# A change to a kernel

A Trainium2 kernel in raw Bass for eight cores. Each change is traced through the code before it is run; then its result is given, and at the end why.

## The inputs

From the reference program:

~~~python
D_MODEL = 2048
BATCH = 4
SEQ = 2048
DEPTH = 1
D_MIX = D_MODEL
ATTN_WIDTH = D_MIX // 2
GMLP_WIDTH = D_MIX - ATTN_WIDTH
ATTN_HEAD_DIM = 128
N_ATTN_HEADS = ATTN_WIDTH // ATTN_HEAD_DIM
DIFF_HALF = ATTN_HEAD_DIM // 2
ROPE_DIM = DIFF_HALF // 4
ROPE_THETA = 500000.0
N_GMLP_HEADS = 8
GMLP_HEAD_DIM = GMLP_WIDTH // N_GMLP_HEADS
CHUNK = 128
Q_BLOCK = 128
QK_WIDTH = N_ATTN_HEADS * 2 * DIFF_HALF
IN_WIDTH = 2 * QK_WIDTH + ATTN_WIDTH + 2 * GMLP_WIDTH
D_FF = 5632
CONV_WIDTH = 3
PLE_DIM = 256
EPS = 1e-6
kernel_name = "hybrid_diffattn_gmlp_convffn_encoder"
def setup_inputs(seed: int = 0) -> dict:
    key = jax.random.key(seed)
    ks = jax.random.split(key, 24)
    f32 = jnp.float32
    nrm = lambda k, shape, s: jax.random.normal(k, shape, f32) * s
    gain = lambda k, shape: 1.0 + 0.05 * jax.random.normal(k, shape, f32)
    L = DEPTH
    x = jax.random.normal(ks[0], (BATCH, SEQ, D_MODEL), f32)
    p = jax.random.normal(ks[1], (DEPTH, BATCH, SEQ, PLE_DIM), f32)
    positions = jnp.broadcast_to(jnp.arange(SEQ, dtype=jnp.int32), (BATCH, SEQ))
    return {
        "x": x,
        "p": p,
        "positions": positions,
        "g_mix": gain(ks[2], (L, D_MODEL)),
        "w_in": nrm(ks[3], (L, D_MODEL, IN_WIDTH), D_MODEL ** -0.5),
        "lambda_q1": nrm(ks[4], (L, DIFF_HALF), 0.1),
        "lambda_k1": nrm(ks[5], (L, DIFF_HALF), 0.1),
        "lambda_q2": nrm(ks[6], (L, DIFF_HALF), 0.1),
        "lambda_k2": nrm(ks[7], (L, DIFF_HALF), 0.1),
        "g_subln": gain(ks[8], (L, ATTN_HEAD_DIM)),
        "gmlp_ln_g": gain(ks[9], (L, GMLP_WIDTH)),
        "gmlp_ln_b": nrm(ks[10], (L, GMLP_WIDTH), 0.02),
        "w_spatial": nrm(ks[11], (L, N_GMLP_HEADS, CHUNK, CHUNK), CHUNK ** -0.5),
        "b_spatial": gain(ks[12], (L, N_GMLP_HEADS, CHUNK)),
        "w_out": nrm(ks[13], (L, D_MIX, D_MODEL), D_MIX ** -0.5),
        "g_ffn": gain(ks[14], (L, D_MODEL)),
        "w_up": nrm(ks[15], (L, D_MODEL, 2 * D_FF), D_MODEL ** -0.5),
        "conv_w": nrm(ks[16], (L, CONV_WIDTH, 2 * D_FF), CONV_WIDTH ** -0.5),
        "conv_b": nrm(ks[17], (L, 2 * D_FF), 0.02),
        "w_down": nrm(ks[18], (L, D_FF, D_MODEL), D_FF ** -0.5),
        "g_ple": gain(ks[19], (L, D_MODEL)),
        "w_ple_gate": nrm(ks[20], (L, D_MODEL, D_MODEL), D_MODEL ** -0.5),
        "w_ple_up": nrm(ks[21], (L, PLE_DIM, D_MODEL), PLE_DIM ** -0.5),
        "g_final": gain(ks[22], (D_MODEL,)),
    }
~~~

## The kernel

This version passes the check below. Parts that the changes do not touch are left out, as marked.

~~~python
import itertools
import math
from contextlib import ExitStack
import numpy as np
import concourse.bass as bass
import concourse.mybir as mybir
from concourse.bass_utils import run_bass_kernel_spmd
F32 = mybir.dt.float32
BF16 = mybir.dt.bfloat16
I32 = mybir.dt.int32
AF = mybir.ActivationFunctionType
ALU = mybir.AluOpType
# ... lines 13 to 19 left out
NB = 342
BLK = ((0, 342), (342, 342), (684, 342))
NT = 1026
# ... lines 23 to 27 left out
    def mark(self, key=None, by=1):
        self.n += by
        if key is not None:
            assert key not in self.value, key
            self.value[key] = self.n
        return self.sem, by
    def at(self, key):
        return self.sem, 1 if self.known is None else self.known[key]
# ... lines 36 to 38 left out
def build(known):
# ... lines 40 to 69 left out
    with ExitStack() as es:
        big = es.enter_context(nc.sbuf_tensor("big", [128, TOTAL], F32))
        ps = es.enter_context(nc.psum_tensor("ps", [128, 8, 512], F32))
        sigs = {}
        def sig(name):
            s = Sig(es.enter_context(nc.semaphore(name)), None if known is None else known["sig"][name])
            sigs[name] = s
            return s
# ... lines 78 to 109 left out
        ZR = carve(4128)
        ZRO = carve(4128)
        ZS = carve(3 * 2080)
# ... lines 113 to 128 left out
        xga = V(Z1, BF16, 16, 1152)
# ... lines 130 to 132 left out
        qT = V(Z4, BF16, 8, 1040)
        mixA = qT
# ... lines 135 to 141 left out
        rown = V(ZR, F32, 1032)
        roth = V(ZRO, F32, 1024)
        KS = [V(ZS + i * 2080, BF16, 1040) for i in range(3)]
        KB = [V(ZS + i * 1040, BF16, 512) for i in range(6)]
# ... lines 146 to 195 left out
        WK, WV, WKR, WQ, WO, WFF = 0, 6, 14, 28, 40, 88
# ... lines 197 to 203 left out
        for g, (p0, n) in enumerate(GROUPS):
# ... lines 205 to 207 left out
            stages.append(("down", g))
        WUP, WDN = {}, {}
        for kind, p in stages:
            if kind == "up":
                WUP[p] = len(wsrc)
                wsrc += [wup_d[p], wup_d[44 + p]]
            else:
                WDN[p] = len(wsrc)
                p0, n = GROUPS[p]
                wsrc += [wdn_d[j, :, p0:p0 + n, :] for j in range(16)]
        WG = len(wsrc)
        wsrc += [wg_d[t] for t in range(16)]
        NWT = len(wsrc)
        MID = (0, 6, 1, 2, 7, 3, 4, 8, 5, 0, 9, 6, 1, 10, 2, 7, 11, 3, 4, 12, 8, 5, 0, 9, 6)
        def wslot(n):
            if n < 60:
                return n % 6
            if n < 85:
                return MID[n - 60]
            return (n - 84) % 6 if n < WG + 6 else n - WG
        WOFF = [ZW + i * 4096 for i in range(6)] + [Z3 + i * 4096 for i in range(8)] + [Z4 + 20480 + i * 4096 for i in range(2)]
        def wt(n, a=16, b=128):
            return V(WOFF[wslot(n)], BF16, a, b)
        w_in = [sig("weight_slot%d" % i) for i in range(16)]
        w_done = {}
        x_in = [sig("x_slot%d" % i) for i in range(8)]
        c_in = {n: sig("const_" + n) for n in ("gcols", "invf", "lamv", "gsub", "lncols", "cw", "wsT", "bias", "pT", "wpu", "sel", "planes")}
        pos_in = sig("positions")
        kb_out = [sig("k_piece%d_moved" % i) for i in range(6)]
        ks_out = [sig("q_piece%d_moved" % i) for i in range(3)]
        h_in = [sig("residual%d" % i) for i in range(8)]
        hh_in = [sig("residual_halo%d" % i) for i in range(2)]
        y_out = [sig("y_stored%d" % i) for i in range(4)]
        y_tail = [sig("y_last_stored%d" % i) for i in range(2)]
        pe_k = sig("pe_keys_and_norms")
        pe_v = sig("pe_values")
        pe_g = sig("pe_gating_and_queries")
        pe_s = sig("pe_scores")
        pe_o = sig("pe_attention_sums")
        pe_w = sig("pe_output_projection")
        pe_u = sig("pe_up")
        pe_d = sig("pe_down")
        pe_p = sig("pe_gate")
        a_x = sig("act_x")
        a_t = sig("act_tables")
        a_g = sig("act_gating")
        a_e = sig("act_exp")
        a_n = sig("act_attention_norms")
        a_h = sig("act_residual")
        a_f = sig("act_ffn")
        a_p = sig("act_gate")
        d_c = sig("dve_constants")
        d_x = sig("dve_x_and_keys")
        d_t = sig("dve_tables")
        d_g = sig("dve_gating_and_queries")
        d_n = sig("dve_attention")
        d_m = sig("dve_mixing")
        d_h = sig("dve_residual")
        d_f = sig("dve_ffn")
        d_p = sig("dve_gate")
        p_x = sig("pool_x")
        p_f = sig("pool_ffn")
        p_g = sig("pool_gate")
        def used(n, s, key):
            w_done[n] = (s, key)
        XB = ((xgb, 0, roth, 8), (xgb, 1, roth, 12), (xga, 0, rown, 0), (xga, 1, rown, 4))
        x_src = [xo_d[bk, i] for bk in range(2) for i in range(8)] + [xa_d[bk, i] for bk in range(2) for i in range(8)]
        x_src += [xh_d[i] for i in range(2)]
        MORE = {0: (0, 1, 2, 3), 2: (4,), 3: (5,), 4: (6,), 5: (7,)}
# ... lines 277 to 291 stand in the diff
        LAG = 4
        def behind(s):
            u, hs = s // 32, s % 32
            if hs == 4 and u >= 2:
                return [("sub", u - 2)]
            if hs in (14, 15) and u >= 1:
                return [("row", u - 1, hs - 14)]
            return []
        ring = [i for s in range(NSTEP) for i in [("e", s)] + behind(s)]
        ring += [("sub", 22), ("row", 23, 0), ("row", 23, 1), ("sub", 23)]
        ring_bank = {item: i % 4 for i, item in enumerate(ring)}
        ring_before = {item: ring[i - 4] for i, item in enumerate(ring) if i >= 4}
        assert ring_bank["sub", 22] == 0
        SPATIAL = {24: 0, 8 * 32 + 8: 15}
        SPATIAL.update({32 * u + 8 + 16 * i: 2 * u - 1 + i for u in range(1, 8) for i in range(2)})
        SPATIAL_HALO = 8 * 32 + 20
        FILL = (0, 0, 0, 1, 1, 1, 2, 1, 1, 1, 2, 1, 1, 1, 2, 1)
        proj = [(b, j, n) for b in range(2) for j in range(16) for n in range(16)]
        fills = {}
        at_ = 0
        for s_ in range(9 * 32 + 6, NSTEP + 3):
            n = FILL[(s_ - 3) % 16]
            fills[s_] = proj[at_:at_ + n]
            at_ += n
        assert at_ % 16 == 0 and at_ + 32 == len(proj), at_
        rest = [proj[at_:at_ + 16], proj[at_ + 16:at_ + 32]]
        flush = {}
# ... lines 319 to 336 left out
        def tensor_program(pe):
            def mm(out, lhsT, rhs, start, stop):
                return pe.matmul(out, lhsT=lhsT, rhs=rhs, start=start, stop=stop)
            def weight(n):
                pe.wait_ge(*w_in[wslot(n)].at(n))
            def key_tile(t, blk, b):
# ... lines 343 to 346 left out
                for kc in range(16):
                    if t == 2 and kc % 2 == 0:
                        pe.wait_ge(*a_x.at(("copy", blk, kc // 2)))
                    elif t == 2:
                        pe.wait_ge(*p_x.at(8 * blk + kc // 2))
                    m = mm(ps[:, b, :], wt(w)[:, kc, :], xg[:, kc, c0:c0 + 512], kc == 0, kc == 15)
                m.then_inc(*pe_k.mark(("k", t, blk)))
                if blk == 3:
                    used(w, pe_k, ("k", t, blk))
            def norm_sums(key, acc, n, tiles, b):
                mm(ps[:, b, 0:n], onesf, acc[:, 0:n], True, True).then_inc(*pe_k.mark(("row", key)))
                for t in range(tiles):
                    m = mm(ps[:, b + 1, t:t + 1], acc[:, t * 128:(t + 1) * 128], onesf[:, 0:1], True, True)
# ... lines 360 to 382 left out
            def value_mm(n, b, kc, half):
                i = n % 16
                xg, t = (xgb, i) if i < 8 else (xga, i - 8)
                return mm(ps[:, b, :], xg[:, kc, t * 128:(t + 1) * 128], wt(WV + 4 * half + kc // 4, 4, 512)[:, kc % 4, :], kc == 0, kc == 15)
# ... lines 387 to 391 left out
            for n in range(12):
                b = value_bank(n)
                for kc in range(16):
                    if n == 0 and kc % 4 == 0:
                        weight(WV + kc // 4)
                    m = value_mm(n, b, kc, 0)
                m.then_inc(*pe_v.mark(("v", n)))
                value_side(n)
            for sx in range(4):
                for n in range(12, 16):
                    if sx == 0:
                        value_bank(n)
                    for kc in range(4 * sx, 4 * sx + 4):
                        m = value_mm(n, VBANK[n % 6], kc, 0)
                    if sx == 3:
                        m.then_inc(*pe_v.mark(("v", n)))
                        value_side(n)
                    elif n == 15:
                        m.then_inc(*pe_v.mark(("slice", sx)))
                used(WV + sx, pe_v, ("slice", sx) if sx < 3 else ("v", 15))
            for n in range(16, 32):
                b = value_bank(n)
                for kc in range(16):
                    if n == 16 and kc % 4 == 0:
                        weight(WV + 4 + kc // 4)
                    m = value_mm(n, b, kc, 1)
                m.then_inc(*pe_v.mark(("v", n)))
                value_side(n)
            for sx in range(4):
                used(WV + 4 + sx, pe_v, ("v", 31))
            for blk in range(4):
                for t in range(2):
                    b = 2 * (blk % 3) + t
                    if blk == 3:
                        pe.wait_ge(*d_x.at(("cos", 0)))
                    elif b < 4:
                        pe.wait_ge(*a_x.at(("v", vbank_before(32, b))))
# ... lines 429 to 448 stand in the diff
                    n = 9 * half + t
                    b = 6 + n % 2
                    if n < 2:
                        pe.wait_ge(*a_x.at(("v", vbank_before(32, b))))
                    else:
                        pe.wait_ge(*a_g.at(("v", n - 2)))
                    for kc in range(16):
                        if t == 0 and kc % 4 == 0:
                            weight(w + kc // 4)
# ... lines 458 to 464 stand in the diff
                                *pe_g.mark(("wsum", i)))
                for sx in range(4):
                    used(w + sx, pe_g, ("v", 9 * half + 8))
            for t in range(4):
                gate_rows(t)
# ... lines 470 to 476 stand in the diff
                    pe.wait_ge(*d_g.at("rot_s"))
                elif t == 3:
# ... lines 479 to 490 stand in the diff
                    pe.wait_ge(*a_n.at(("ln",) + before[1:]))
                else:
                    pe.wait_ge(*a_n.at(("rm_ln", before[1])))
            def scores(s):
                (b, hh), kt, c = units[s // 32], s % 32 // 2, s % 2
                if s % 32 == 0:
                    pe.wait_ge(*d_n.at(("qz", s // 32)))
                if s == 0:
                    for i in range(6):
                        pe.wait_ge(*kb_out[i].at("all"))
                ring_free(("e", s))
                mm(ps[:, ring_bank["e", s], 0:NB], kT[:, hh, kt * 128:(kt + 1) * 128], qz[s // 32 % 2][:, c, :], True, True).then_inc(*pe_s.mark(s))
            def weighted(s):
                (b, hh), kt, c, u = units[s // 32], s % 32 // 2, s % 2, s // 32
                pe.wait_ge(*a_e.at(s))
# ... lines 506 to 512 stand in the diff
            def row_sums(u, half):
                if half == 0:
                    if u:
                        pe.wait_ge(*d_n.at(("s3", u - 1)))
                    else:
                        pe.wait_ge(*a_g.at(("v", 16)))
                for w in range(16):
                    g = w % 4
                    m = mm(ps[32 * g:32 * g + 32, 6, 0:NB], onesb[:, 0:32], Pb[(16 * u + 8 * half + w // 2) % NP][:, w % 2, :],
                           half == 0 and w < 4, half == 1 and w >= 12)
                m.then_inc(*pe_o.mark(("sum", 2 * u + half)))
            bank7 = [(a_g, ("v", 17))]
            def spatial(n):
                grp, hh = n // 8, n % 8
                pe.wait_ge(*bank7[0][0].at(bank7[0][1]))
                if n == 0:
                    pe.wait_ge(*d_g.at(("vn", 8)))
                for i in range(4):
                    m = mm(ps[:, 7, i * 128:(i + 1) * 128], gel[:, 4 * grp + i, hh * 128:(hh + 1) * 128], wsTb[:, hh, :], True, True)
                m.then_inc(*pe_o.mark(("sp", n)))
                bank7[0] = (d_m, ("sp", n))
            def spatial_halo():
                pe.wait_ge(*bank7[0][0].at(bank7[0][1]))
                for hh in range(8):
                    m = mm(ps[:, 7, 2 * hh:2 * hh + 2], gel[:, 8, hh * 128:(hh + 1) * 128], wsTb[:, hh, 0:2], True, True)
                m.then_inc(*pe_o.mark("sp_halo"))
                bank7[0] = (d_m, "sp_halo")
            def sub_norm(u):
                ring_free(("sub", u))
                pe.wait_ge(*d_n.at(("sq3", u)))
                for n in range(3):
                    m = mm(ps[:, ring_bank["sub", u], 0:NB], onesb, SP3[n], n == 0, n == 2)
                m.then_inc(*pe_o.mark(("sub", u)))
            def row_sum(u, c):
# ... lines 547 to 550 left out
                mm(ps[:, ring_bank["row", u, c], 0:NB], selw[:, c, :], RP[2], True, True).then_inc(*pe_o.mark(("row", u, c)))
            def project(b, j, n):
                kc = (n + 8) % 16
# ... lines 554 to 562 left out
                if j == 0 and n >= 8:
                    pe.wait_ge(*d_n.at(("out", 8 * b + kc)))
                src = mixA if kc < 8 else mixG
                m = mm(ps[:, bk, 0:NB], wt(w)[:, kc, :], src[:, kc % 8, b * NB:(b + 1) * NB], n == 0, n == 15)
                if n == 15:
                    m.then_inc(*pe_w.mark((b, j)))
                    used(w, pe_w, (b, j))
                    if bk == 7:
                        bank7[0] = (d_h, (b, j))
            for s in range(NSTEP + LAG):
# ... lines 573 to 592 left out
                for item in behind(s):
                    if item[0] == "sub":
                        sub_norm(item[1])
                    else:
                        row_sum(item[1], item[2])
            def last_tile(m_, n0, n1):
# ... lines 599 to 614 left out
                for n in range(n0, n1):
                    kc = (n + 8) % 16
# ... lines 617 to 620 left out
                    src = mixA if kc < 8 else mixG
                    m = mm(ps[:, bk, 0:NB], wt(w)[:, kc, :], src[:, kc % 8, 2 * NB:NT], n == 0, n == 15)
                if n1 == 16:
                    m.then_inc(*pe_w.mark((2, m_)))
                    used(w, pe_w, (2, m_))
# ... lines 626 to 641 left out
            def up_tile(f, w):
                weight(w)
                bs = TB[f % 2]
# ... lines 645 to 651 left out
                for bi, (x0, n) in enumerate(BLK):
                    for i, kc in enumerate(OJ):
                        if f == 0 and bi == 0:
                            if kc in (13, 14):
                                pe.wait_ge(*d_h.at(("hg", kc)))
                            pe.wait_ge(*a_h.at(("hg", kc)))
                        m = mm(ps[:, bs[bi], 0:n], wt(w)[:, kc, :], hg[:, kc, x0:x0 + n], i == 0, i == 15)
                m.then_inc(*pe_u.mark(f))
                used(w, pe_u, f)
                if f == 0:
                    for b in range(3):
# ... lines 663 to 667 left out
                        mm(ps[:, 6 + b % 2, 0:NB], onesf, acc, True, True).then_inc(*pe_u.mark(("ss", b)))
            f = 0
            dn = 0
            for kind, p in stages:
# ... lines 672 to 677 left out
                else:
                    p0, n = GROUPS[p]
                    for j in range(16):
# ... lines 681 to 690 left out
                        for i in range(n - held):
                            if j == 0:
                                pe.wait_ge(*d_f.at(("act", p0 + i)))
                            for bk in range(2):
                                m = mm(ps[:, bs[bk], :], wt(w, n, 128)[:, i, :], actb[(p0 + i) % 31][:, bk * 512:(bk + 1) * 512], i == 0, i == n - 1)
                        if held and j == 1:
                            pe.wait_ge(*d_f.at(("act", p0 + n - 1)))
                            for d in (dn - 1, dn):
                                for bk in range(2):
                                    m = mm(ps[:, DB[d % 4][bk], :], wt(WDN[p] + d - dn + 1, n, 128)[:, n - 1, :],
                                           actb[(p0 + n - 1) % 31][:, bk * 512:(bk + 1) * 512], False, True)
                                m.then_inc(*pe_d.mark(d))
                                used(WDN[p] + d - dn + 1, pe_d, d)
                        elif not held:
                            m.then_inc(*pe_d.mark(dn))
                            used(w, pe_d, dn)
                        dn += 1
            def norm_sum(bk, again, b):
                c0, n = GB[bk]
                mm(ps[:, b, 0:n], onesf, hac3[:, c0:c0 + n], True, True).then_inc(*pe_p.mark(("ss", bk, again)))
            for bk, (c0, n) in enumerate(GB):
                for j in range(16):
# ... lines 713 to 726 left out
                    for kc in range(16):
                        if g == 0:
                            pe.wait_ge(*a_f.at(("xp", kc)))
                        m = mm(ps[:, ga, 0:n], wt(WG + j)[:, kc, :], xp[:, kc, c0:c0 + n], kc == 0, kc == 15)
# ... lines 731 to 747 left out
                    for kc in range(2):
                        m = mm(ps[:, pb, 0:n], wpu[:, kc, j * 128:(j + 1) * 128], pTb[:, kc, c0:c0 + n], kc == 0, kc == 1)
# ... lines 750 to 753 left out
            mm(ps[:, 0, 0:n], onesf, hac3[:, c0:c0 + n], True, False)
            pe.wait_ge(*a_p.at(("sq", 46)))
            mm(ps[:, 0, 0:n], onesf, sqc[0][:, 0:n], False, False)
            pe.wait_ge(*a_p.at(("sq", 47)))
            mm(ps[:, 0, 0:n], onesf, sqc[1][:, 0:n], False, True).then_inc(*pe_p.mark("last"))
        def scalar_program(ac):
# ... lines 760 to 779 left out
            def norm(key, dst, n, tile, tiles):
                ac.wait_ge(*d_x.at(("row", key)))
                act(dst, dst, AF.Ln).then_inc(*a_x.mark(("row_ln", key)))
                ac.wait_ge(*a_x.at(("row_ln", key)))
                act(dst, dst, AF.Exp, scale=-0.5).then_inc(*a_x.mark(("row", key)))
# ... lines 785 to 806 left out
            def value_side(n):
                for what, which in side_steps(n):
# ... lines 809 to 812 left out
                    elif what == "norm":
                        norm("halo", rown[:, 1024:1026], 2, 16, 1)
# ... lines 815 to 828 left out
                act(Vt[:, T, half * 512:(half + 1) * 512], ps[:, VBANK[n % 6], :], AF.Copy, scale=rtok[:, T:T + 1]).then_inc(
                    *a_x.mark(("v", n)))
                value_side(n)
            def gate_values(half):
                for t in range(9):
                    n = 9 * half + t
                    T = t if t < 8 else 16
                    ac.wait_ge(*pe_g.at(("v", n)))
                    if n == 8:
                        ac.wait_ge(*a_x.at(("col", "halo")))
                    act(gel[:, t, half * 512:(half + 1) * 512], ps[:, 6 + n % 2, :], AF.Gelu, scale=rtok[:, T:T + 1]).then_inc(
                        *a_g.mark(("v", n)))
            def gate_rows(t):
                ac.wait_ge(*d_g.at(("u", t)))
                act(uT[:, t, 0:NT], ut[t % 2][:, 0:NT], AF.Gelu).then_inc(*a_g.mark(("u", t)))
            for t in range(4):
                gate_rows(t)
            gate_values(0)
            for t in range(4, 8):
                gate_rows(t)
            ac.wait_ge(*d_g.at(("rot", 2, 1)))
            for c in range(2):
                dst, src = placed(qT, KS[1], 56, c, 0, NT)
                ac.dma_start(out=dst, in_=src).then_inc(*ks_out[1].mark(("q", 1) if c else None, 16))
            gate_values(1)
            def gate_rstd():
                ac.wait_ge(*d_g.at("mr"))
# ... lines 856 to 867 stand in the diff
                act(LA, LA, AF.Exp, scale=-1.0).then_inc(*a_n.mark(("inv", u)))
            def sub_log(u):
                if u == 0:
                    ac.wait_ge(*d_c.at("ones"))
                ac.wait_ge(*pe_o.at(("sub", u)))
                act(RM, ps[:, ring_bank["sub", u], 0:NB], AF.Ln, scale=1.0 / 128, bias=epsc).then_inc(*a_n.mark(("rm_ln", u)))
            def sub_rstd(u):
                ac.wait_ge(*a_n.at(("rm_ln", u)))
                act(RM, RM, AF.Exp, scale=-0.5).then_inc(*a_n.mark(("rm", u)))
            hsq_last = [None]
            def square(b, j):
                hd = h[:, j, b * NB:(b + 1) * NB]
                ac.wait_ge(*d_h.at((b, j)))
                if j == 0:
                    act(hacc[:, b * NB:(b + 1) * NB], hd, AF.Square).then_inc(*a_h.mark(("sq", b, j)))
                else:
                    if hsq_last[0]:
                        ac.wait_ge(*d_h.at(("sq",) + hsq_last[0]))
                    act(hsq, hd, AF.Square).then_inc(*a_h.mark(("sq", b, j)))
                    hsq_last[0] = (b, j)
            for s in range(NSTEP):
                u, hs, k = s // 32, s % 32, s // 2
                ac.wait_ge(*pe_s.at(s))
# ... lines 891 to 901 stand in the diff
                    else:
                        row_log(item[1], item[2])
                if u >= 2 and hs == 6:
                    sub_rstd(u - 2)
                if u >= 1 and hs == 16:
                    row_inverse(u - 1)
                if s in flush:
                    square(*flush[s])
            sub_log(22)
            sub_rstd(22)
            row_log(23, 0)
            row_log(23, 1)
            row_inverse(23)
            def mlp_rows(j):
                ac.wait_ge(*d_h.at((1, j)))
                act(hg[:, j, 0:2 * NB], h[:, j, 0:2 * NB], AF.Copy, scale=gcols[:, 1, j:j + 1]).then_inc(*a_h.mark(("hg0", j)))
            for j in OJ[:5]:
                mlp_rows(j)
            sub_log(23)
            sub_rstd(23)
            for b, j in flush_end:
                square(b, j)
            for m_ in range(16):
                j = OJ[m_]
                hd = h[:, j, 2 * NB:NT]
                ac.wait_ge(*d_h.at((2, m_)))
# ... lines 928 to 938 left out
            for kind, p in stages:
                if kind == "up":
                    for sel in range(2):
# ... lines 942 to 953 left out
                        act(ta[sel], hf[sel][:, 1:1025], AF.Identity, scale=cw[:, blk, 1:2], bias=cw[:, blk, 3:4]).then_inc(*a_f.mark(("mid", f)))
# ... lines 955 to 1018 left out
        def vector_program(ve):
            def tt(out, a, b, op):
                return ve.tensor_tensor(out=out, in0=a, in1=b, op=op)
# ... lines 1022 to 1044 left out
            def norm(key, dst, n, tile, tiles, b):
                ve.wait_ge(*pe_k.at(("row", key)))
                ts2(dst, ps[:, b, 0:n], 1.0 / D, EPS, ALU.mult, ALU.add).then_inc(*d_x.mark(("row", key)))
# ... lines 1048 to 1088 left out
            def halo(i):
                a = ACC[1]
                ve.wait_ge(*x_in[i].at(32 + i))
                tt(xga[:, 8 * i:8 * i + 8, 1024:1152], XS[i].rearrange("p (a b) -> p a b", a=8),
# ... lines 1093 to 1101 left out
            def table_step(what, which):
# ... lines 1103 to 1144 left out
                elif step == "H":
# ... lines 1146 to 1148 left out
                    tt(tab, tab, (roth, rown)[which][:, 0:n], ALU.mult).then_inc(*d_t.mark(key))
            for n in range(32):
                for what, which in side_steps(n):
                    if what == "halo":
                        halo(which)
                    elif what == "norm":
                        norm("halo", rown[:, 1024:1026], 2, 16, 1, 4)
                    elif what not in ("pos", "G0", "G1"):
                        table_step(what, which)
            for blk in range(4):
                bk = XB[blk][1]
                c, sn = (TO if blk < 2 else (TC, TS))
                c, sn = c[:, bk * 512:bk * 512 + 512], sn[:, bk * 512:bk * 512 + 512]
                b1 = 2 * (blk % 3)
                ve.wait_ge(*pe_k.at(("k", 0, blk)))
                if blk:
                    ve.wait_ge(*d_x.at(("rope", blk - 1, 1)))
                else:
                    ve.wait_ge(*pe_k.at(("col", "halo")))
                    ve.wait_ge(*d_t.at((1, "H1")))
                tt(RT[0], ps[:, b1, :], c, ALU.mult).then_inc(*d_x.mark())
                tt(RT[1], ps[:, b1, :], sn, ALU.mult).then_inc(*d_x.mark())
                ve.wait_ge(*pe_k.at(("k", 1, blk)))
                tt(RT[2], ps[:, b1 + 1, :], sn, ALU.mult).then_inc(*d_x.mark(("sin", blk)))
                tt(RT[3], ps[:, b1 + 1, :], c, ALU.mult).then_inc(*d_x.mark(("cos", blk)))
                i = k_slot()
                ve.wait_ge(*d_x.at(("sin", blk)))
                tt(KB[i], RT[0], RT[2], ALU.subtract).then_inc(*d_x.mark(("rope", blk, 0)))
                i = k_slot()
# ... lines 1178 to 1184 stand in the diff
                tt(b3(ut[t % 2]), ps[:, b:b + 3, 0:NB], b3(rown), ALU.mult).then_inc(*d_g.mark(("u", t)))
            def gate_stats(n):
                half, t = n // 9, n % 9
                ve.wait_ge(*a_g.at(("v", n)))
                ve.bn_stats(out=bnst[:, t, half, :], in_=gel[:, t, half * 512:(half + 1) * 512]).then_inc(*d_g.mark(("stats", n)))
                if half == 1:
                    ve.wait_ge(*d_g.at(("stats", n)))
                    ve.bn_aggr(out=bnmv[:, t, :], in_=bnst[:, t, :, :].rearrange("p a b -> p (a b)")).then_inc(*d_g.mark(("mean", t)))
            for t in range(4):
                gate_rows(t)
            for n in range(9):
                gate_stats(n)
            for t in range(4, 8):
                gate_rows(t)
            ve.wait_ge(*pe_g.at(("q", 0)))
            ve.wait_ge(*a_g.at(("u", 7)))
            tt(b3(ut[0]), ps[:, 0:3, 0:NB], b3(TC), ALU.mult).then_inc(*d_g.mark("rot_c"))
            tt(b3(ut[1]), ps[:, 0:3, 0:NB], b3(TS), ALU.mult).then_inc(*d_g.mark("rot_s"))
            ve.wait_ge(*pe_g.at(("q", 1)))
            for i in range(6):
                ve.wait_ge(*kb_out[i].at("all"))
            for bi, (x0, n) in enumerate(BLK):
                if bi:
                    ve.wait_ge(*d_g.at(("rot", bi - 1, 1)))
                tt(RQ[0], ps[:, 3 + bi, 0:NB], TS[:, x0:x0 + n], ALU.mult).then_inc(*d_g.mark(("sin", bi)))
                ve.wait_ge(*d_g.at(("sin", bi)))
                tt(KS[0][:, x0:x0 + n], ut[0][:, x0:x0 + n], RQ[0], ALU.subtract).then_inc(*d_g.mark(("rot", bi, 0)))
                tt(RQ[1], ps[:, 3 + bi, 0:NB], TC[:, x0:x0 + n], ALU.mult).then_inc(*d_g.mark(("cos", bi)))
                ve.wait_ge(*d_g.at(("cos", bi)))
                tt(KS[1][:, x0:x0 + n], RQ[1], ut[1][:, x0:x0 + n], ALU.add).then_inc(*d_g.mark(("rot", bi, 1)))
            def query_pad(u):
                b, hh = units[u]
                if u >= 2:
# ... lines 1218 to 1230 stand in the diff
                        ve.memset(qz[i], 0.0).then_inc(*d_g.mark(("zero", i)))
                s = (2, 0, 1, 2, 0, 1)[t - 2]
                b = TB[t % 2][0]
                ve.wait_ge(*pe_g.at(("q", t)))
                if t >= 3:
                    ve.wait_ge(*ks_out[s].at(("q", (0, 1, 2, 3, 4)[t - 3])))
                tt(b3(KS[s]), ps[:, b:b + 3, 0:NB], b3(rown), ALU.mult).then_inc(*d_g.mark(("q", t)))
            gate_stats(9)
            ve.wait_ge(*c_in["lncols"].at(0))
            ve.wait_ge(*c_in["bias"].at(0))
            for hh in range(8):
                if hh % 4 == 0:
# ... lines 1243 to 1255 stand in the diff
            def split_rows(u):
                src = ps[:, 6, 0:NB]
                ve.wait_ge(*pe_o.at(("sum", 2 * u + 1)))
                if u:
                    ve.wait_ge(*pe_o.at(("row", u - 1, 1)))
                else:
                    ve.wait_ge(*c_in["planes"].at(0))
                copy(RP[0], src).then_inc(*d_n.mark(("s3a", u)))
                ve.wait_ge(*d_n.at(("s3a", u)))
                stt(RS, RP[0], planes[:, 0:1], src, ALU.mult, ALU.add).then_inc(*d_n.mark(("s3b", u)))
                ve.wait_ge(*d_n.at(("s3b", u)))
                copy(RP[1], RS).then_inc(*d_n.mark(("s3c", u)))
                ve.wait_ge(*d_n.at(("s3c", u)))
                stt(RP[2], RP[1], planes[:, 1:2], RS, ALU.mult, ALU.add).then_inc(*d_n.mark(("s3", u)))
            def spatial(n):
                grp, hh = n // 8, n % 8
                sx = SPT[n % 2]
                ve.wait_ge(*pe_o.at(("sp", n)))
                if n >= 2:
                    ve.wait_ge(*d_m.at(("mix", n - 2)))
                else:
                    ve.wait_ge(*d_g.at("rot_s"))
                stt(sx.rearrange("p (a b) -> p a b", a=4), ps[:, 7, :].rearrange("p (a b) -> p a b", a=4), lncols[:, 0, hh:hh + 1],
                    biash[:, hh, :].unsqueeze(1).broadcast_to([128, 4, 128]), ALU.mult, ALU.add).then_inc(*d_m.mark(("sp", n)))
                dst = mixG[:, hh, grp * 512:(grp + 1) * 512]
                ve.wait_ge(*d_m.at(("sp", n)))
                tt(dst, dst, sx, ALU.mult).then_inc(*d_m.mark(("mix", n)))
# ... lines 1283 to 1335 left out
            for s in range(NSTEP + LAG):
# ... lines 1337 to 1352 left out
                if u < 23 and hs == 13:
                    query_pad(u + 1)
# ... lines 1355 to 1394 left out
            for kind, p in stages:
                if kind == "up":
                    for sel in range(2):
                        b = TB[f % 2][0]
# ... lines 1399 to 1484 left out
        def gpsimd_program(pl):
            def weight(n):
                src, s = wsrc[n], wslot(n)
# ... lines 1488 to 1495 left out
                dst = V(WOFF[s], BF16, 2048) if len(src.shape) == 2 else V(WOFF[s], BF16, src.shape[1], 128)
                pl.dma_start(out=dst, in_=src).then_inc(*w_in[s].mark(n, 16))
# ... lines 1498 to 1546 left out
        def sync_program(sp):
            def const(name, out, in_):
                sp.dma_start(out=out, in_=in_).then_inc(*c_in[name].mark(0, 16))
            def x_piece(p):
                if p >= 8:
                    sp.wait_ge(*a_x.at(("sq", (p - 8) // 8, (p - 8) % 8)))
                    sp.wait_ge(*p_x.at(p - 8))
                if p < 34:
                    sp.dma_start(out=XS[p % 8], in_=x_src[p]).then_inc(*x_in[p % 8].mark(p, 16))
            kb_n = [0]
            def move_keys(r0, blk, key):
                i = kb_n[0] % 6
                col = (1024 if blk < 2 else 0) + XB[blk][1] * 512
                sp.wait_ge(*d_x.at(key))
                for c in range(2):
                    dst, src = placed(kT, KB[i], r0, c, col, 512)
                    sp.dma_start(out=dst, in_=src).then_inc(*kb_out[i].mark(kb_n[0] if c else None, 16))
# ... lines 1564 to 1573 left out
                x_piece(8 + i)
            for blk in range(4):
                if blk < 3:
                    for i in range(4):
                        if 8 * blk + 12 + i < 34:
                            x_piece(8 * blk + 12 + i)
                if blk == 3:
                    const("lncols", lncols, lncols_d)
                    const("cw", cw, cw_d)
                    const("planes", planes, planes_d)
                for t in range(2, 8):
                    move_keys(8 * t - 16, blk, ("rest", t, blk))
                    if blk < 3 and t < 6 and 8 * blk + 14 + t < 34:
                        x_piece(8 * blk + 14 + t)
            sp.wait_ge(*a_x.at(("sq", 3, 7)))
            sp.wait_ge(*p_x.at(31))
            sp.dma_start(out=posi[:, 0:1024], in_=pos_d[0]).then_inc(*pos_in.mark(0, 16))
            sp.wait_ge(*d_t.at((0, "pos")))
            sp.dma_start(out=posi[:, 0:NT], in_=pos_d[1]).then_inc(*pos_in.mark(1, 16))
            for blk in range(4):
                for which in range(2):
                    move_keys(48 + 8 * which, blk, ("rope", blk, which))
            sp.wait_ge(*pe_k.at(("k", 1, 1)))
            const("bias", biash, bsb_d)
            def move_queries(s, r0, t):
                for c in range(2):
                    dst, src = placed(qT, KS[s], r0, c, 0, NT)
# ... lines 1601 to 1609 stand in the diff
                sp.dma_start(out=h[:, 2 * i:2 * i + 2, 512:684], in_=src_h[1][i][:, :, 0:172]).then_inc(*h_in[i].mark("first", 16))
            def residual_last(i):
                sp.wait_ge(*h_in[i].at("first"))
                sp.dma_start(out=h[:, 2 * i:2 * i + 2, 684:1024], in_=src_h[1][i][:, :, 172:512]).then_inc(*h_in[i].mark("last", 16))
            def residual_halo(i):
                src = xh_d[i].rearrange("p (a b) -> p a b", a=8)[:, :, 0:2]
                sp.dma_start(out=h[:, 8 * i:8 * i + 8, 1024:1026], in_=src).then_inc(*hh_in[i].mark("tail", 16))
            for u in range(1, 17):
                if 5 <= u <= 8:
                    continue
                sp.wait_ge(*a_e.at(32 * u + 12))
                if u <= 4:
                    residual_first(u - 1)
                elif u <= 12:
                    if u == 9:
                        sp.wait_ge(*d_m.at("sp_halo"))
                    residual_first(u - 5)
                else:
                    residual_last(u - 9)
            residual_halo(1)
            sp.wait_ge(*pe_o.at(("sum", 47)))
            residual_last(0)
            residual_last(1)
            sp.wait_ge(*pe_o.at(("sub", 23)))
            residual_last(2)
            residual_last(3)
            residual_halo(0)
            for g in list(range(32)) + list(range(32, 48, 2)):
                bk, j = g // 16, g % 16
                c0, n = GB[bk]
                sp.wait_ge(*(p_g if g in POOL_LAST else d_p).at(("y", g)))
                sp.dma_start(out=y_d[j, :, c0:c0 + n], in_=h[:, j, c0:c0 + n]).then_inc(*y_out[j % 4].mark(g, 16))
            for i in range(4):
                sp.wait_ge(*y_out[i].at(44 + i if i % 2 == 0 else 28 + i))
            for i in range(2):
                sp.wait_ge(*y_tail[i].at(45 + 2 * i))
# ... lines 1646 to 1736 left out
~~~

## The check

Each version is built for the chip and then run in the instruction-level simulator with its race detector on. The run must end, and the outputs must be finite and agree with the reference within bounds. A version can fail by a data race, a semaphore race, a deadlock, NaN or inf, wrong values, a read of memory that it has not written, or a refusal by the build. The simulator fills memory that was never written with NaN and refuses most reads of bytes that still belong to an earlier tile.

## Change 1, to the kernel above

~~~diff
--- before.py
+++ after.py
@@ -277,15 +277,17 @@
         SQN = [(b, i) for b in range(4) for i in range(1, 8)]
         VBANK = (6, 7, 0, 1, 2, 3)
         TB = ((0, 1, 2), (3, 4, 5))
+        def ubanks(t):
+            return TB[(t + 1) % 2] if t < 4 else TB[t % 2]
         units = [(b, hh) for b in range(3) for hh in range(8)]
         TABLE = ["pos", "ang"] + [s + str(i) for i in range(2) for s in "ABCDEFGH"]
         side = [("halo", 0), ("halo", 1)] + [(s, 0) for s in TABLE] + [("norm", 0)] + [(s, 1) for s in TABLE]
         def side_steps(n):
             a = sum(1 + (i + 1) % 2 for i in range(n))
             return side[a:] if n == 31 else side[a:a + 1 + (n + 1) % 2]
-        def placed(dst, src, r0, c, x0, n):
+        def placed(dst, src, r0, c, x0, n, s0=0):
             d0 = 64 * c + r0
-            return dst[d0:d0 + 8, :, x0:x0 + n], src[64 * c:64 * c + 64, 0:n]
+            return dst[d0:d0 + 8, :, x0:x0 + n], src[64 * c:64 * c + 64, s0:s0 + n]
         def vbank_before(n, b):
             return max((m for m in range(n) if VBANK[m % 6] == b), default=None)
         NSTEP = 32 * 24
@@ -429,20 +431,25 @@
                     else:
                         pe.wait_ge(*d_x.at(("col", "halo")))
                     key_tile(t, blk, b)
-            def own_tile(w, t, name):
+            def own_tile(w, t, name, banks):
                 weight(w)
                 for bi, (x0, n) in enumerate(BLK):
                     for kc in range(16):
-                        m = mm(ps[:, TB[t % 2][bi], 0:n], wt(w)[:, kc, :], xga[:, kc, x0:x0 + n], kc == 0, kc == 15)
-                m.then_inc(*pe_g.mark((name, t)))
-                used(w, pe_g, (name, t))
+                        m = mm(ps[:, banks[bi], 0:n], wt(w)[:, kc, :], xga[:, kc, x0:x0 + n], kc == 0, kc == 15)
+                    if (name, t) == ("q", 7):
+                        m.then_inc(*pe_g.mark((name, t, bi)))
+                if (name, t) == ("q", 7):
+                    used(w, pe_g, (name, t, 2))
+                else:
+                    m.then_inc(*pe_g.mark((name, t)))
+                    used(w, pe_g, (name, t))
             pe.wait_ge(*d_x.at(("halo_x", 1)))
             def gate_rows(t):
                 if t >= 2:
-                    pe.wait_ge(*d_g.at(("u", t - 2)))
+                    pe.wait_ge(*d_g.at(("u", 3 if t == 4 else t - 2)))
                 else:
-                    pe.wait_ge(*d_x.at(("cos", 3 - t)))
-                own_tile((16, 24)[t // 4] + t % 4, t, "u")
+                    pe.wait_ge(*d_x.at(("cos", 2 + t)))
+                own_tile((16, 24)[t // 4] + t % 4, t, "u", ubanks(t))
             def gate_values(half):
                 w = (20, 36)[half]
                 for t in range(9):
@@ -458,7 +465,7 @@
                         m = mm(ps[:, b, :], xga[:, kc, t * 128:(t + 1) * 128], wt(w + kc // 4, 4, 512)[:, kc % 4, :], kc == 0, kc == 15)
                     m.then_inc(*pe_g.mark(("v", n)))
                     if n == 9:
-                        pe.wait_ge(*d_g.at(("q", 7)))
+                        pe.wait_ge(*d_g.at(("q", 5)))
                         pe.wait_ge(*c_in["wsT"].at(0))
                         for i in range(2):
                             mm(ps[:, 4 + i, :], onesb, wsTb[:, 4 * i:4 * i + 4, :].rearrange("p a b -> p (a b)"), True, True).then_inc(
@@ -470,7 +477,7 @@
             gate_values(0)
             for t in range(4, 8):
                 gate_rows(t)
-            for t in range(8):
+            for t in range(7):
                 if t < 2:
                     pe.wait_ge(*d_g.at(("u", 6 + t)))
                 elif t == 2:
@@ -479,12 +486,14 @@
                     pe.wait_ge(*d_g.at(("rot", 2, 1)))
                 else:
                     pe.wait_ge(*d_g.at(("q", t - 2)))
-                own_tile(WQ + t, t, "q")
+                own_tile(WQ + t, t, "q", TB[t % 2])
             gate_values(1)
+            pe.wait_ge(*d_g.at(("bias", 7)))
+            own_tile(WQ + 7, 7, "q", TB[1])
             def ring_free(item):
                 before = ring_before.get(item)
                 if before is None:
-                    pe.wait_ge(*d_g.at(("q", 6 if ring_bank[item] < 3 else 7)))
+                    pe.wait_ge(*d_g.at(("q", 6) if ring_bank[item] < 3 else ("q", 7, 0)))
                 elif before[0] == "e":
                     pe.wait_ge(*a_e.at(before[1]))
                 elif before[0] == "row":
@@ -506,7 +515,7 @@
                 if kt == 0 and u:
                     pe.wait_ge(*d_n.at(("xo", u - 1, c)))
                 elif kt == 0:
-                    pe.wait_ge(*d_g.at(("bias", 7)))
+                    pe.wait_ge(*d_g.at(("q", 7, 1 + c)))
                 m = mm(ps[:, 4 + c, 0:NB], Vt[:, kt, hh * 128:(hh + 1) * 128], Pb[s // 2 % NP][:, c, :], kt == 0, kt == 15)
                 if kt == 15:
                     m.then_inc(*pe_o.mark(("o", u, c)))
@@ -856,12 +865,13 @@
                 act(mr, mr, AF.Ln).then_inc(*a_g.mark("mr_ln"))
                 ac.wait_ge(*a_g.at("mr_ln"))
                 act(mr, mr, AF.Exp, scale=-0.5).then_inc(*a_g.mark("mr"))
+            gate_rstd()
             def row_log(u, c):
                 ac.wait_ge(*pe_o.at(("row", u, c)))
                 if u:
                     ac.wait_ge(*d_n.at(("o", u - 1)))
                 else:
-                    ac.wait_ge(*d_g.at(("q", 7)))
+                    ac.wait_ge(*d_g.at(("q", 7, 2)))
                 act(LA[:, c, :], ps[:, ring_bank["row", u, c], 0:NB], AF.Ln).then_inc(*a_n.mark(("ln", u, c)))
             def row_inverse(u):
                 ac.wait_ge(*a_n.at(("ln", u, 1)))
@@ -891,11 +901,9 @@
                 if s % 2 == 0 and k >= NP and k % 8 == NP % 8:
                     ac.wait_ge(*pe_o.at(("sum", (k - NP) // 8)))
                 elif s == 22:
-                    ac.wait_ge(*ks_out[1].at(("q", 7)))
+                    ac.wait_ge(*ks_out[1].at(("q", 7, 2)))
                     ac.wait_ge(*ks_out[2].at(("q", 5)))
                 act(Pb[k % NP][:, s % 2, :], ps[:, ring_bank["e", s], 0:NB], AF.Exp, scale=0.125).then_inc(*a_e.mark(s))
-                if s == 7:
-                    gate_rstd()
                 for item in behind(s):
                     if item[0] == "sub":
                         sub_log(item[1])
@@ -1178,7 +1186,7 @@
                 ve.wait_ge(*d_x.at(("cos", blk)))
                 tt(KB[i], RT[3], RT[1], ALU.add).then_inc(*d_x.mark(("rope", blk, 1)))
             def gate_rows(t):
-                b = TB[t % 2][0]
+                b = ubanks(t)[0]
                 ve.wait_ge(*pe_g.at(("u", t)))
                 if t >= 2:
                     ve.wait_ge(*a_g.at(("u", t - 2)))
@@ -1218,13 +1226,15 @@
                     ve.wait_ge(*pe_s.at(32 * (u - 1) - 1))
                 if u == 0:
                     for t in (5, 6, 7):
-                        ve.wait_ge(*ks_out[(2, 0, 1)[t - 5]].at(("q", t)))
+                        ve.wait_ge(*ks_out[(2, 0, 1)[t - 5]].at(("q", t) if t < 7 else ("q", 7, 0)))
+                if u == 1:
+                    ve.wait_ge(*ks_out[1].at(("q", 7, 2)))
                 if u < 2:
                     ve.wait_ge(*d_g.at(("zero", u)))
                 for c in range(2):
                     copy(qz[u % 2][64 * c:64 * c + 64, c, :], qT[64 * c:64 * c + 64, hh, b * NB:(b + 1) * NB]).then_inc(
                         *d_n.mark(("qz", u) if c else None))
-            for t in range(2, 8):
+            for t in range(2, 7):
                 if t == 3:
                     ve.wait_ge(*d_g.at(("rot", 2, 1)))
                     for i in range(2):
@@ -1243,13 +1253,17 @@
                     ve.wait_ge(*pe_g.at(("wsum", hh // 4)))
                 stt(biash[:, hh, :], ps[:, 4 + hh // 4, hh % 4 * 128:hh % 4 * 128 + 128], lncols[:, 1, hh:hh + 1], biash[:, hh, :],
                     ALU.mult, ALU.add).then_inc(*d_g.mark(("bias", hh)))
-            for n in range(10, 16):
-                gate_stats(n)
-            query_pad(0)
-            for n in range(16, 18):
+            for n in range(10, 18):
                 gate_stats(n)
             ve.wait_ge(*d_g.at(("mean", 8)))
             ts(mr, bnmv[:, :, 1], EPS, ALU.add).then_inc(*d_g.mark("mr"))
+            for bi, (x0, n) in enumerate(BLK):
+                if bi == 2:
+                    query_pad(0)
+                ve.wait_ge(*pe_g.at(("q", 7, bi)))
+                if bi == 0:
+                    ve.wait_ge(*ks_out[1].at(("q", 4)))
+                tt(KS[1][:, x0:x0 + n], ps[:, 3 + bi, 0:NB], rown[:, x0:x0 + n], ALU.mult).then_inc(*d_g.mark(("q", 7, bi)))
             ve.wait_ge(*a_g.at("mr"))
             for i in range(9):
                 ts2(gel[:, i, :], gel[:, i, :], bnmv[:, i, 0:1], mr[:, i:i + 1], ALU.subtract, ALU.mult).then_inc(*d_g.mark(("vn", i)))
@@ -1601,9 +1615,14 @@
                     sp.dma_start(out=dst, in_=src).then_inc(*ks_out[s].mark(("q", t) if c else None, 16))
             sp.wait_ge(*d_g.at(("rot", 2, 0)))
             move_queries(0, 48, 0)
-            for t in range(2, 8):
+            for t in range(2, 7):
                 sp.wait_ge(*d_g.at(("q", t)))
                 move_queries((2, 0, 1, 2, 0, 1)[t - 2], 8 * t - 16, t)
+            for bi, (x0, n) in enumerate(BLK):
+                sp.wait_ge(*d_g.at(("q", 7, bi)))
+                for c in range(2):
+                    dst, src = placed(qT, KS[1], 40, c, x0, n, x0)
+                    sp.dma_start(out=dst, in_=src).then_inc(*ks_out[1].mark(("q", 7, bi) if c else None, 16))
             src_h = [[xa_d[bk, i].rearrange("p (a b) -> p a b", a=2) for i in range(8)] for bk in range(2)]
             def residual_first(i):
                 sp.dma_start(out=h[:, 2 * i:2 * i + 2, 0:512], in_=src_h[0][i]).then_inc(*h_in[i].mark(None, 16))
~~~

### Trace

1. Hunks in order.
 - `ubanks` is new: u tiles 0 to 3 swap bank triples. `placed` gains a source column `s0`.
 - `own_tile` takes `banks`; tile q7 marks `pe_g` once per block.
 - PE `gate_rows` waits change: `("u", 3)` at t=4, `cos` 2+t at t=0 and 1.
 - The `wsum` matmuls at n=9 wait for q5 rather than q7.
 - The PE q loop stops at 6; q7 is issued after `gate_values(1)`, behind `("bias", 7)`, in banks 3 to 5.
 - `ring_free` and `weighted` wait for pieces of q7.
 - `gate_rstd` moves ahead of the exp loop; `row_log(0)` waits for `("q", 7, 2)`; exp s=22 waits for `ks_out[1]` at `("q", 7, 2)`.
 - DVE: `ubanks`; `query_pad` waits for `("q", 7, 0)`, and at u=1 for `("q", 7, 2)`; q7 is done in three blocks with `query_pad(0)` ahead of the third.
 - Sync: three pairs of DMAs from KS[1], all on `ks_out[1]`.

2. Banks of the u tiles. t=0 takes (3,4,5), t=1 (0,1,2), t=2 (3,4,5), t=3 (0,1,2), t=4 (0,1,2), t=5 (3,4,5), t=6 (0,1,2), t=7 (3,4,5). Does each wait cover its last reader? Rotary keys used b1 = 2*(blk%3): blk 1 in 2,3; blk 2 in 4,5; blk 3 in 0,1. t=0 waits for `cos` 2, which on DVE's in-order counter also covers `cos` 1, hence banks 3,4,5. t=1 waits for `cos` 3, covering 0,1 and bank 2. t=2 and 3 wait for u0 and u1. t=4 waits for u3, the reader of 0-2; t=5 waits for u3 too, which follows u2, the reader of 3-5. t=6 waits for u4, t=7 for u5, q0 for u6, q1 for u7. DVE reads `ubanks(t)[0]`, the same triples. The swap is sound.

3. Banks 3 to 5 around `wsum` and q7. At n=9, PE waits for `d_g` q5. q5 is the last tile in TB[1] before it, since q6 sits in TB[0]. `wsum` then fills banks 4 and 5, and DVE reads them in the eight `bias` steps. q7 waits for `("bias", 7)`, which also follows q5's read of bank 3. The weight is n=35, slot 5. Weights 36 to 39 take slots 0 to 3 and weight 41 is the next in slot 5, so moving the use of 35 later does not collide with the weights of `gate_values(1)`. `used(w, pe_g, ("q", 7, 2))` records the real last read.

4. Is there a cycle? DVE runs q2..q6, `gate_stats(9)`, bias 0..7, stats 10..17, `mr`, then q7. PE runs values 9..17, waits for bias 7, then does q7's three blocks. ACT computes values 9..17, then `gate_rstd` on `mr`. DVE marks `mr` before it waits for q7, and `query_pad(0)` waits only for DMAs whose data DVE has already produced and for DVE's own `zero` mark. PE's scores(0) waits for `("qz", 0)` after all q7 matmuls are issued. No loop appears.

5. First uses in attention. Ring banks 0-2 wait for q6, bank 3 for `("q", 7, 0)`, whose read is bank 3. `weighted` at kt=0 waits for `("q", 7, 1 + c)`, matching the reader of bank 4+c. `query_pad(0)` copies columns 0:342 of qT, which are block 0 only; block 1 and 2 DMAs write other columns. Units with b ≥ 1 start at u=8, beyond the u=1 wait for the full count. The DMA source `src[64*c:64*c+64, x0:x0+n]` is what DVE wrote in KS[1]. Can an early exp overwrite `rown` before DVE reads its third block? Pb's placement is left out, so nothing is concluded there.

6. The counter of `ks_out[1]`. Increments in mark order:
 - q1, two DMAs from ACT: total 32.
 - q4, two DMAs from sync: 64. DVE waits for this at block 0 through `ve.wait_ge(*ks_out[1].at(("q", 4)))`, before `("q", 7, 0)` is marked, so every earlier increment has landed by then.
 - `("q", 7, 0)`: 96. `("q", 7, 1)`: 128. `("q", 7, 2)`: 160.
 The wait of interest is `ve.wait_ge(*ks_out[(2, 0, 1)[t - 5]].at(("q", t) if t < 7 else ("q", 7, 0)))`, that is, ≥ 96.

7. Can only block 0's DMAs bring the counter to 96? DVE issues `tt` for block 0, `tt` for block 1 with its mark `("q", 7, 1)`, and only then enters `query_pad(0)` at bi == 2. Sync, for bi=1, does `sp.wait_ge(*d_g.at(("q", 7, bi)))` and at once issues the next two DMAs on the same semaphore. It has no wait on `ks_out[1]` between block 0 and block 1. So up to four DMAs, worth 64 increments, may be in flight while DVE waits for the first 32 of them.

8. Does queue order close this? The Trainium skill's page on DMA bandwidth and descriptors says a DMA's 16 increments come from engines that finish separately, that completion is not FIFO per issuing engine, and that two in-flight DMAs sharing a semaphore can let a threshold pass before the first has landed. Here block 0 might have delivered 28 of its 32 and block 1 four, giving 96 with part of head rows 40-47 of qT stale. `copy(qz...)` would then read bytes a DMA is still writing. The order is unprotected.

9. Is the same pattern elsewhere among the printed lines? `residual_last` waits for `"first"` before adding; `y_out` is waited for only at its final total; `kb_out` at `"all"` likewise. q4 to q7 was separated by DVE's wait. The waits for `("q", 7, 2)` are at 160, the last printed mark on this semaphore, so they are unambiguous. Only the wait at 96 is a mid-count one with later increments unordered against it.

10. Weighing. Banks, weights and deadlock all close. The one fault is the wait at 96, which increments of block 1's DMAs can help meet. It is a matter of structure: sync is free to issue block 1 before DVE's wait is met, whatever the timing. The race detector should report it as a semaphore race; a data race on qT would be its consequence. The remaining doubt is whether the simulator treats DMAs of one queue as ordered.

Verdict before the run: it fails with a semaphore race (chance of passing: 14 in 100).

### Result

The version failed with a semaphore race.

~~~text
SemaphoreRace: DVE (I-18292) waits for semaphore $144 q_piece1_moved >= 96, which can be met by SP (I-21969) (incremented it to 80), SP (I-21970) (incremented it to 96) and also by SP (I-21970) (incremented it to 96), SP (I-21972) (incremented it to 112): on hardware the wait may pass after either.
~~~

## Trying a fix

Step 7 found it: I-21969 and I-21970, raising q_piece1_moved to 80 and 96, are block 0's DMAs; I-21972, to 112, is block 1's first. A repair can order block 1's increments after block 0's; one sync wait does this. No other printed semaphore shows the slip.

~~~diff
--- before.py
+++ after.py
@@ -1621,4 +1621,6 @@
             for bi, (x0, n) in enumerate(BLK):
                 sp.wait_ge(*d_g.at(("q", 7, bi)))
+                if bi == 1:
+                    sp.wait_ge(*ks_out[1].at(("q", 7, 0)))
                 for c in range(2):
                     dst, src = placed(qT, KS[1], 40, c, x0, n, x0)
~~~

Sync issues block 1 only after the count reaches 96, so its increments follow those that the vector engine's wait counts. Block 2 stands behind the same wait. No count changes, and block 0's DMAs depend on nothing later, so no cycle arises. The remaining risk is a hidden data race: early exps may write Pb over rown or KS[1] while q7's last block is in use, and Pb's placement is left out. Chance of passing: 82 in 100.

The patched version passed the check.

The run confirms that the wait before block 1 removes the reported race and that no second fault shows, the Pb risk of the forecast included; the patched version was not run on a chip. The patch cures the fault. It gives up one overlap: the DMAs of blocks 1 and 2, and all that sync issues after them, now stand behind block 0's landing, while the split of q7 into three blocks stays.

## Why change 1 failed

The rule comes from the Trainium skill's DMA bandwidth page: only a DMA's full 16 means that its data landed. For a wait for at least a count, an uncounted increment is safe when it is ordered after the wait or after the increments that the wait counted.

Before the change q7 had one pair of DMAs, the last on `ks_out[1]`, so nothing later could help meet the wait for it.

A chip could be harmed: `copy(qz...)` could read q7's rows of `qT` before they land. The page records stale reads on trn2 from this pattern in one test program; this kernel on a chip is not run.

The trace in hindsight. Steps 6 to 8 decided it, with the true cause and the right value: 64 + 32 = 96. The message settles step 10's doubt: the checker does not take the increments of two DMAs of one queue as ordered.

Step 8 has a false example, "28 of its 32 and block 1 four". The destination has 8 partitions and the source 64. By the skill page's rule k is then 8, so the sequencer adds 16 − 8 = 8 at once per DMA, and block 1 cannot stand at four. Its two DMAs give 16 without data, so block 0 may be 16 short.

Step 5 left Pb's placement open because those lines are left out. The patched version passed, so no second fault stood behind the first.

To carry over. When a change splits one transfer into pieces on a shared semaphore, check for each partial-count wait whether a later piece's DMA can be issued before that wait is met and before the earlier pieces' increments have arrived; if it can, the threshold does not prove the earlier piece landed.
